# A change to a kernel

A Trainium2 kernel in Tile. Each change is traced through the code before it is run; then its result is given, and at the end why.

## The inputs

From the reference program:

~~~python
D_MODEL = 1024
BATCH = 1
SEQ = 512
DEPTH = 1
GRID_W = 64
CTX_LEN = 256
CONV_W = 1024
CONV_K = 3
N_HEADS = 16
HEAD_DIM = 64
ATTN_W = N_HEADS * HEAD_DIM
WIN_ROWS_MAX = 8
WIN_COLS = 16
ROPE_BASE = 10000.0
EPS = 1e-6
N_BRANCH = 2
IN_SIZES = [CONV_W] * 4 + [ATTN_W] * 4 + [D_MODEL] * N_BRANCH
IN_COLS = sum(IN_SIZES)
K_OFF = 4 * CONV_W + ATTN_W
V_END = 4 * CONV_W + 3 * ATTN_W
MEM_LEN = 256
N_DIFF_HEADS = 4
DIFF_V_DIM = 2 * HEAD_DIM
N_FOX_HEADS = 8
N_MEM_HEADS = 4
MEM_HEAD_DIM = D_MODEL // N_MEM_HEADS
D_FF = 4 * D_MODEL
N_BUCKETS = 32
MAX_DISTANCE = 128
Q_BLOCK = 128
DIFF_QK_W = N_DIFF_HEADS * 2 * HEAD_DIM
DIFF_V_W = N_DIFF_HEADS * DIFF_V_DIM
FOX_W = N_FOX_HEADS * HEAD_DIM
IN_SPLITS = [DIFF_QK_W, DIFF_QK_W, DIFF_V_W, FOX_W, FOX_W, FOX_W, N_FOX_HEADS, D_MODEL, D_MODEL]
IN_COLS_2 = int(sum(IN_SPLITS))
IN_OFFSETS = [int(v) for v in np.cumsum(IN_SPLITS)[:-1]]
_drawn_inputs = setup_inputs
def setup_inputs(seed=0):
    out = dict(first_inputs(seed))
    for name, value in second_inputs(seed + 1).items():
        if name != "x":
            out[name + "_2"] = value
    return out
def setup_inputs(seed=0):
    import zlib
    import numpy as np
    out = dict(_drawn_inputs(seed))
    spreads = {}
    factors = {'conv_b': 7.726,
     'rpb': 8.0,
     'lambda_q1_2': 8.0,
     'lambda_k1_2': 3.715,
     'lambda_q2_2': 3.159,
     'g_subln_2': 8.0,
     'g_mix_2': 3.924,
     'g_mem_q_2': 8.0,
     'g_mem_kv_2': 8.0,
     'g_mlp_2': 8.862,
     'g_final_2': 8.749}
    for name, (base, spread) in spreads.items():
        noise = np.random.default_rng([zlib.crc32(name.encode()), seed]).standard_normal(out[name].shape)
        drawn = base * np.exp(spread * noise) if base else spread * noise
        out[name] = __import__('jax').numpy.asarray(drawn.astype(out[name].dtype))
    for name, factor in factors.items():
        out[name] = (out[name] * factor).astype(out[name].dtype)
    return out
~~~

## The kernel

This version passes the check below. Parts that the changes do not touch are left out, as marked.

~~~python
import math
from collections import deque
from contextlib import ExitStack, contextmanager
import numpy as np
import concourse.bacc as bacc
import concourse.bass as bass
import concourse.tile as tile
from concourse import mybir
from concourse.bass_utils import run_bass_kernel_spmd
F32 = mybir.dt.float32
F32R = mybir.dt.float32r
AF = mybir.ActivationFunctionType
ALU = mybir.AluOpType
AX = mybir.AxisListType
PSUM = bass.MemoryType.PSUM
NEG = -1.0e30
EPS = 1e-6
SWAP16 = [i ^ 16 for i in range(32)]
C_BMOD, C_PREG, C_CW, C_CB, C_GKV, C_SUB = 0, 24, 32, 56, 64, 72
NCOL = 73
START = 6
LAG = 30
NORM = 24
EARLY = 2
def weight_order():
    o = []
    kv = [("wkvk", i) for i in range(8)] + [("wkvv", i) for i in range(8)]
    for i in range(16):
        o.append(("wmod", i))
        if i >= START:
            o.append(kv.pop(0))
    o += kv
    o += [("wv", i) for i in range(8)]
    for t in range(8):
        o += [("wink", t), ("winq", t)] + ([("winz", t)] if t < 6 else [])
    o += [("winz", 6), ("winz", 7)] + [("wmod", 16 + i) for i in range(8)]
    for t in range(8):
        o += [("winc", t), ("winx", t), ("winza", t), ("winb", t)]
    for t in range(8):
        o += [("wingb", t), ("woa", t), ("winga", t), ("woc", t)]
    o += [("wo", i) for i in range(8)]
    o += [("w2va", i) for i in range(4)] + [("w2vb", i) for i in range(4)]
    for t in range(4):
        o += [("w2qa", t), ("w2ka", t)]
    for t in range(4):
        o += [("w2qb", t), ("w2kb", t)]
    for t in range(EARLY):
        o += [("w2ga", t), ("w2gb", t)]
    for t in range(EARLY):
        o += [("wdf", t)]
    for t in range(EARLY, 8):
        o += [("w2ga", t), ("w2gb", t), ("wdf", t)]
    o += [("wo2", i) for i in range(8)]
    o += [("wqm", i) for i in range(8)]
    o += [("wom", i) for i in range(8)]
    for half in range(2):
        o += [("w1", 16 * half + i) for i in range(16)]
        o += [("w2", 16 * half + i) for i in range(16)]
    return o
class Net:
    def __init__(self, ctx, tc, I, out):
        self.tc, self.nc, self.I, self.out = tc, tc.nc, I, out
        self.stack = ctx
        self.cst = self.pool("cst", 1)
        self.wr = self.pool("wr", 2)
        self.wh = self.pool("wh", 4)
# ... lines 67 to 72 left out
        self.tps = self.pool("tps", 2, space=PSUM)
        self.dr = self.pool("dr", 1, space=bass.MemoryType.DRAM)
        self.order = weight_order()
        self.pos = self.loaded = self.conved = 0
        self.raw, self.conv = {}, {}
        self.gens = deque()
        self.later = []
        self.done = 0
        self.cnt = 0
        self.pn = 4
        self.lo_pool = 0
    def pool(self, name, bufs, **kw):
        return self.stack.enter_context(self.tc.tile_pool(name=name, bufs=bufs, **kw))
    @contextmanager
    def scope(self):
        old = self.stack
        with ExitStack() as st:
            self.stack = st
            yield
        self.stack = old
    def t(self, pool, shape, name, dt=F32R):
        return pool.tile(list(shape), dt, tag=name, name=name)
    def big(self, name):
        return self.px.tile([128, 2, 8, 512], F32R, tag="x", name=name)
    def s(self, name="s", shape=(128, 512), dt=F32):
        return self.psb.tile(list(shape), dt, tag="s", name=name)
    def m(self, shape=(128, 8), name="m", dt=F32):
        return self.pm.tile(list(shape), dt, tag="m", name=name)
    def accp(self):
        return self.acc.tile([128, 512], F32, tag="acc", name="acc")
    def sp(self):
        return self.sps.tile([128, 512], F32, tag="sp", name="sp")
    def tp(self):
        return self.tps.tile([128, 512], F32, tag="tp", name="tp")
    def matmul(self, *args, **kw):
        return self.tc.keep_in_program_order(self.nc.tensor.matmul(*args, **kw))
    def transpose(self, *args):
        return self.tc.keep_in_program_order(self.nc.tensor.transpose(*args))
    def after(self, n, fn):
        self.later.append((self.done + n, fn))
    def pump(self, n=1):
        self.done += n
        due = [e for e in self.later if e[0] <= self.done]
        self.later = [e for e in self.later if e[0] > self.done]
        for _, fn in due:
            fn()
        self.cnt += n
        while self.cnt >= self.pn:
            self.cnt -= self.pn
            self.step()
    def step(self):
        if self.gens:
            try:
                next(self.gens[0])
            except StopIteration:
                self.gens.popleft()
    def flush(self):
        due, self.later = self.later, []
        for _, fn in due:
            fn()
    def drain(self):
        self.flush()
        while self.gens:
            self.step()
    def pipeline(self, items, stages, lags, ready):
        todo, flight, tick = deque(items), [], 0
        while todo or flight:
            idle = True
            if todo and ready(todo[0]):
                flight.append([todo.popleft(), tick, 0])
            for f in list(flight):
                while f[2] < len(stages) and tick - f[1] >= lags[f[2]]:
                    r = stages[f[2]](f[0])
                    f[2] += 1
                    if r is False:
                        continue
                    if r is not None:
                        yield from r
                    idle = False
                    yield
                if f[2] == len(stages):
                    flight.remove(f)
            tick += 1
            if idle:
                yield
    def ahead(self, load, conv):
        n = len(self.order)
        while self.loaded < min(load, n):
            name, i = self.order[self.loaded]
            if self.loaded < 32:
                t = self.t(self.p0, (128, 1024), "f", F32)
            else:
                t = self.t(self.wr, (128, 1024), "wr", F32)
            self.nc.sync.dma_start(t, self.I[name][i])
            self.raw[self.loaded] = t
            self.loaded += 1
        while self.conved < min(conv, n):
            t = self.raw.pop(self.conved)
            h, l = self.t(self.wh, (128, 1024), "wh"), self.t(self.wl, (128, 1024), "wl")
            self.nc.scalar.copy(h, t)
            e = self.nc.gpsimd if self.lo_pool and self.conved % self.lo_pool == 0 else self.nc.vector
            e.tensor_tensor(l, t, h.bitcast(F32), ALU.subtract)
            self.conv[self.conved] = (h, l)
            self.conved += 1
    def get(self, name, i, look=2):
        assert self.order[self.pos] == (name, i), (self.order[self.pos], name, i)
        p = self.pos
        self.ahead(p + 1, p + 1)
        self.ahead(p + 1 + look, p + 1 + look)
        self.ahead(p + (3 if p >= 32 else 5) + look, 0)
        self.pos += 1
        return self.conv.pop(p)
    def mm3(self, ps, wh, wl, xh, xl, first, last):
        mm = self.matmul
        mm(ps, wh, xh, start=first, stop=False)
        mm(ps, wh, xl, start=False, stop=False)
        mm(ps, wl, xh, start=False, stop=last)
        self.pump(3 if xh.shape[-1] > 256 else 1.5)
    def f_mm(self, ps, w, X, n0, n1, k0=0):
        wh, wl = (t.rearrange("p (k f) -> p k f", k=8) for t in w)
        K = len(X)
        for k in range(K):
            self.mm3(ps, wh[:, k0 + k], wl[:, k0 + k], X[k][:, 0, n0:n1], X[k][:, 1, n0:n1], k == 0, k == K - 1)
    def f_unit(self, name, i, X):
        w = self.get(name, i)
        ps = self.accp()
        self.f_mm(ps, w, X, 0, 512)
        return ps
    def f_units_split(self, units, X, evicts):
        ws = [self.get(*u, look=0) for u in units]
        ps = [self.accp() for _ in units]
        for half in range(2):
            n0 = 256 * half
            if half:
                self.flush()
            for u in range(len(units)):
                self.f_mm(ps[u][:, n0 : n0 + 256], ws[u], X, n0, n0 + 256)
        for u in range(len(units)):
            evicts[u](ps[u])
    def t_phase(self, names, L, evict, tail=1):
        n = len(names)
        accs = [self.accp() for _ in range(4)]
        K = 2 * n
        def part(c, w, u):
            wh, wl = (t.rearrange("p (k f) -> p k f", k=2) for t in w)
            mm = self.matmul
            for i in range(2):
                k = 2 * u + i
                xh, xl = (L[k][:, j, 128 * c : 128 * c + 128] for j in range(2))
                mm(accs[c], xh, wh[:, i], start=k == 0, stop=False)
                mm(accs[c], xh, wl[:, i], start=False, stop=False)
                mm(accs[c], xl, wh[:, i], start=False, stop=k == K - 1)
                self.pump(3)
        for u in range(n - tail):
            w = self.get(*names[u])
            for c in range(4):
                part(c, w, u)
        ws = [self.get(*names[u], look=0) for u in range(n - tail, n)]
        for c in range(4):
            if c == 3:
# ... lines 233 to 236 left out
    def rstd(self, ms, n):
        r = self.m((128, 8), "rstd")[:, :n]
        self.nc.gpsimd.tensor_scalar(r, ms, 1.0, EPS, ALU.mult, ALU.add)
        self.nc.gpsimd.tensor_tensor(r, r, self.nhalf[:, :n], ALU.pow)
        return r
    def hilo(self, dh, dl, src, scale=None):
        nc = self.nc
        if scale is None:
            nc.scalar.copy(dh, src)
            nc.vector.tensor_tensor(dl, src, dh.bitcast(F32), ALU.subtract)
        else:
            nc.scalar.activation(dh, src, AF.Copy if isinstance(scale, float) else AF.Identity, scale=scale)
            nc.vector.scalar_tensor_tensor(dl, src, scale, dh.bitcast(F32), ALU.mult, ALU.subtract)
    def transposes(self, ps, src, n):
        for j in range(n):
            self.transpose(ps[:, 128 * j : 128 * j + 128], src[:, 128 * j : 128 * j + 128], self.ident)
    def norm_to_f(self, c, x, gB, X):
# ... lines 254 to 260 left out
        for h in range(2):
            sl = slice(512 * h, 512 * h + 512)
            nc.vector.scalar_tensor_tensor(xn[h], x[:, sl], r, gB[:, sl], ALU.mult, ALU.mult)
        def turn():
            for h in range(2):
                t = self.tp()
                self.transposes(t, xn[h], 4)
                sl = (slice(4 * h, 4 * h + 4), slice(128 * c, 128 * c + 128))
                self.hilo(X[:, 0, sl[0], sl[1]], X[:, 1, sl[0], sl[1]], t.rearrange("p (k n) -> p k n", k=4))
        self.after(NORM, turn)
    def bcast(self, pool, name, n=1024):
        t = self.t(pool, (128, 1024), "gB", F32)
        self.nc.sync.dma_start(t[:, :n], self.I[name].to_broadcast([128, n]))
        return t
# ... lines 275 to 315 left out
        nc, I = self.nc, self.I
        t = lambda shape, name, dt=F32: self.t(self.cst, shape, name, dt)
        self.cond = t([128, 16], "cond")
# ... lines 319 to 339 left out
    def col(self, j):
        return self.colv[:, j : j + 1]
    def phase0(self):
        nc, I = self.nc, self.I
# ... lines 344 to 352 left out
        nc.scalar.activation(cm, self.cond, AF.Tanh, scale=0.5)
# ... lines 354 to 359 left out
        def load_x():
            i = len(xs)
            if i < 6:
                x = f4()
                nc.sync.dma_start(x, I["xp"][i] if i < 4 else I["ctx"][i - 4])
                xs.append(x)
        def scaled(x):
            xn = f4()
            ms = self.m((128, 8), "ms")
            nc.scalar.activation(xn, x, AF.Square, scale=1 / 32, accum_out=ms[:, 0:1])
            r = self.rstd(ms[:, 0:1], 1)
            nc.vector.tensor_scalar(x, x, r, None, ALU.mult)
            return x
        MT = [memT[k // 2][:, k % 2] for k in range(8)]
        msb = []
        st = {}
        def mod_unit(i):
            b, kk = divmod(i, 4)
            wh, wl = (t.rearrange("p (k f) -> p k f", k=2) for t in self.get("wmod", i))
            if kk == 0:
                st["mp"] = self.accp()
            mp = st["mp"]
            for j in range(2):
                k = 2 * kk + j
                self.matmul(mp[0:4, :], self.m4[:, k, 0:4], wh[:, j], start=k == 0, stop=False)
                self.matmul(mp[0:2, :], self.m4[:, k, 0:2], wl[:, j], start=False, stop=k == 7)
            if kk == 3:
                mb = self.s("msb", (4, 512))
                nc.scalar.copy(mb, mp[0:4, :])
                msb.append(mb)
        self.mod_unit, self.msb = mod_unit, msb
        def memk(i):
            ps = self.accp()
            self.f_mm(ps[:, :256], self.get("wkvk", i), MT, 0, 256)
            kf = self.s("kf", (128, 2, 256), F32R)
            self.hilo(kf[:, 0], kf[:, 1], ps[:, :256])
            nc.sync.dma_start(self.km_d[i // 2][:, i % 2], kf.bitcast(F32))
# ... lines 397 to 415 left out
        done = []
        for x in mem:
            scaled(x)
        def mem_turn():
            for c in range(2):
                xn = mem[c]
                for k4 in range(2):
                    t = self.tp()
                    self.transposes(t, xn[:, 512 * k4 : 512 * k4 + 512], 4)
                    for j in range(4):
                        k = 4 * k4 + j
                        T = memT[k // 2]
                        self.hilo(T[:, k % 2, 0, 128 * c : 128 * c + 128], T[:, k % 2, 1, 128 * c : 128 * c + 128],
                                  t[:, 128 * j : 128 * j + 128], self.col(C_GKV + k))
# ... lines 430 to 448 left out
        A = self.t(self.cst, [128, 8, 2], "A", F32)
# ... lines 450 to 454 left out
        for k in range(8):
            for src, e, dst, n in ((done[0:4], 0, self.hT[k], 4), (done[4:6], 1, self.hc[k], 2)):
# ... lines 457 to 460 left out
                N = 128 * n
# ... lines 462 to 468 left out
    def bias_tables(self):
# ... lines 470 to 474 left out
        R = self.s("rpb")[0:16, 0:465].rearrange("h (r j) -> h r j", r=15)
        nc.gpsimd.dma_start(R, self.I["rpb"])
        T = [self.t(self.p1, (16, 4, 31, 8), "f", F32) for _ in range(2)]
# ... lines 478 to 487 left out
    def strips(self, rb, oh):
        nc = self.nc
        ps = self.tp()
        self.matmul(ps[0:4, :], rb, oh, start=True, stop=True)
        f = self.t(self.p1, (4, 640), "f", F32)
        nc.vector.tensor_scalar(f[:, 0:512], ps[0:4, :], -1.0, None, ALU.mult)
        nc.vector.memset(f[:, 512:640], -NEG)
        nc.sync.dma_start(self.strip_d, f.unsqueeze(1).to_broadcast([4, 128, 640]))
# ... lines 496 to 521 left out
    def rope(self, ps, rotate=0):
        nc = self.nc
        u, r, w = self.s("u"), self.s("r"), self.s("w")
        nc.vector.tensor_tensor(u, ps, self.cos, ALU.mult)
        nc.vector.stream_shuffle(r, ps, SWAP16)
        nc.gpsimd.tensor_tensor(r, r, self.sin, ALU.mult)
        n = 512 - rotate
        nc.gpsimd.tensor_tensor(w[:, 0:n], u[:, rotate:512], r[:, rotate:512], ALU.add)
        if rotate:
            nc.gpsimd.tensor_tensor(w[:, n:512], u[:, 0:rotate], r[:, 0:rotate], ALU.add)
        return w
    def stack_q(self, pool, src, scale):
        nc = self.nc
        q = self.t(pool, (128, 2, 512), "q")
        for j in range(2):
            b, o = slice(64 * j, 64 * j + 64), slice(64 - 64 * j, 128 - 64 * j)
            nc.scalar.activation(q[b, j], src[b], AF.Copy, scale=scale)
            nc.vector.scalar_tensor_tensor(q[o, j], src[b], scale, q[b, j].bitcast(F32), ALU.mult, ALU.subtract)
        return q
    def stack_k(self, pool, src, n, name):
        nc = self.nc
        k, l = self.t(pool, (128, 2, n), name), self.t(pool, (128, n), name + "l")
        for j in range(2):
            b, o = slice(64 * j, 64 * j + 64), slice(64 - 64 * j, 128 - 64 * j)
            nc.scalar.copy(k[b, j], src[b])
            nc.scalar.copy(k[o, j], src[b])
            nc.vector.tensor_tensor(l[b], src[b], k[b, j].bitcast(F32), ALU.subtract)
        return k, l
    def scores2(self, s, q, j, cols, kk, kl):
        b = slice(64 * j, 64 * j + 64)
        self.matmul(s, q[:, j, cols], kk, start=True, stop=False)
        self.matmul(s, q[b, j, cols], kl, start=False, stop=True)
    def softmax(self, s, bias, N):
        nc = self.nc
        P = self.s("P")
        mx = self.m((128, 4), "mx")
        nc.vector.tensor_tensor_reduce(P[:, :N], s[:, :N], bias, 1.0, -NEG, ALU.add, ALU.min, mx[:, 0:1])
        nc.scalar.activation(P[:, :N], P[:, :N], AF.Exp, scale=-1.0, bias=mx[:, 0:1], accum_out=mx[:, 1:2])
        nc.vector.reciprocal(mx[:, 2:3], mx[:, 1:2])
        nc.gpsimd.tensor_scalar(P[:, :N], P[:, :N], mx[:, 2:3], 1.0, ALU.mult, ALU.mult)
        return P
    def pv2(self, o, v, PT, cols, blocks, first=False, last=False, parts=(0, 1)):
        for e in parts:
            P = PT[:, e].rearrange("p c i n -> p (c i) n")[:, blocks]
            self.matmul(o[:, cols], v, P, start=first and e == parts[0], stop=last and e == parts[-1])
    def pv_out(self, w, o, j):
        b = slice(64 * j, 64 * j + 64)
        self.nc.scalar.copy(w[b], o[64:128])
        self.nc.vector.tensor_tensor(w[b], o[0:64], w[b], ALU.add)
    def silu2(self, ps):
        z = self.s("z")
        self.nc.scalar.activation(z, ps, AF.Tanh, scale=0.5)
        self.nc.vector.scalar_tensor_tensor(z, z, 1.0, ps, ALU.add, ALU.mult)
        return z
    def phase_attn(self):
        nc = self.nc
        ppt, pp, pc = self.pool("ppt", 2), self.pool("pp", 2), self.pool("pc2", 1)
# ... lines 579 to 584 left out
        st, zs = {}, {}
        items = [dict(t=t, j=j, c=c) for t in range(8) for j in range(2) for c in range(4)]
        def scores(it):
            t, j, c = it["t"], it["j"], it["c"]
            h = 2 * t + j
# ... lines 590 to 599 left out
            else:
                two = lambda x: x.rearrange("p (t n) -> p t n", n=128)[:, 0:4:3]
                self.scores2(s[:, 0:256], q, j, cols, two(kk[:, j]), two(kl[b]))
            self.scores2(s[:, 256:512], q, j, cols, ck[:, j], cl[b])
            it["P"] = self.softmax(s, bias[h % 2][:, c // 3], 512)
        def trans(it):
            h, c = 2 * it["t"] + it["j"], it["c"]
            tp = self.tp()
            self.transposes(tp, it.pop("P"), 4)
            d = [st["PT", h][:, e, c].rearrange("p i n -> p (i n)") for e in range(2)]
            self.hilo(d[0], d[1], tp)
        def pv(it):
            return pv_head(it["t"], it["j"]) if it["c"] == 3 else False
        def pv_head(t, j):
            v = st[t][3]
            PT = st.pop(("PT", 2 * t + j))
            o = self.accp()
            c = lambda a, n=1: slice(128 * a, 128 * (a + n))
            V = lambda kt: v[:, kt, j]
            self.pv2(o, V(4), PT, c(0, 4), slice(2, 16, 4), first=True)
            self.pv2(o, V(1), PT, c(0, 2), slice(1, 5, 3))
            self.pv2(o, V(2), PT, c(1, 2), slice(5, 9, 3))
            yield
            self.pv2(o, V(3), PT, c(2, 2), slice(9, 14, 4))
            self.pv2(o, V(0), PT, c(0), slice(0, 1))
            self.pv2(o, V(0), PT, c(3), slice(12, 13))
            self.pv2(o, V(5), PT, c(0, 4), slice(3, 16, 4), last=True)
            if j == 0:
                st["w", t] = self.s("w")
            self.pv_out(st["w", t], o, j)
            if j == 0:
                return
            while t not in zs:
                yield
            w, z = st.pop(("w", t)), zs.pop(t)
            nc.vector.scalar_tensor_tensor(z[:, 64:512], w[:, 0:448], 0.5, z[:, 64:512], ALU.mult, ALU.mult)
            nc.vector.scalar_tensor_tensor(z[:, 0:64], w[:, 448:512], 0.5, z[:, 0:64], ALU.mult, ALU.mult)
            p = self.t(pc, (128, 2, 512), "pB")
            self.hilo(p[:, 0], p[:, 1], z)
            nc.sync.dma_start(self.pB_d[t], p.bitcast(F32))
            del st[t]
        self.gens.append(self.pipeline(items, [scores, trans, pv], [0, 2, 3], lambda it: it["t"] in st))
        self.pn = 3.7
        self.lo_pool = 0
        for t in range(8):
            v = self.t(pp, (128, 6, 2, 128), "v")
            nc.sync.dma_start(v.bitcast(F32), self.v_d[:, :, 2 * t : 2 * t + 2].rearrange("k p h e -> p k h e"))
            w = self.get("wink", t)
            ps, pk = self.accp(), self.accp()
            self.f_mm(ps, w, self.hT, 0, 512)
            u = self.rope(ps)
            self.f_mm(pk[:, :256], w, self.hc, 0, 256)
# ... lines 652 to 654 left out
            q = self.stack_q(pp, u, -0.125)
            self.after(LAG, lambda t=t, e=(q, k, kc, v): st.__setitem__(t, e))
            if t < 6:
                zs[t] = self.silu2(self.f_unit("winz", t, self.hT))
        for t in (6, 7):
            zs[t] = self.silu2(self.f_unit("winz", t, self.hT))
        for i in range(8):
            self.mod_unit(16 + i)
            self.pump(6)
        for b in range(2):
            ps = self.tp()
            self.matmul(ps, self.sel[0:4, 2:130], self.msb[b][0:4, :], start=True, stop=True)
            sl = slice(512 * b, 512 * b + 512)
            bB, gB = self.s("bB"), self.s("pgB")
            nc.sync.dma_start(bB, self.I["bgt"][:, sl].to_broadcast([128, 512]))
            nc.sync.dma_start(gB, self.I["postg"][:, sl].to_broadcast([128, 512]))
            nc.vector.tensor_tensor(bB, ps, bB, ALU.add)
            nc.vector.tensor_tensor(self.G[:, sl], bB, gB, ALU.mult)
        self.drain()
        self.pn = 4
        self.lo_pool = 0
    def phase_conv(self):
        nc = self.nc
        pab, pu = self.pool("pab", 8), self.pool("pu", 1)
        self.pA, self.pB = ([self.t(pab, (128, 2, 512), n) for _ in range(8)] for n in ("pA", "pB"))
        for t in range(8):
            nc.sync.dma_start(self.pB[t].bitcast(F32), self.pB_d[t])
        for t in range(8):
            ps = self.f_unit("winc", t, self.hT)
            cc = self.s("cc")
            nc.scalar.copy(cc, ps)
            ps = self.f_unit("winx", t, self.hT)
            u = self.t(pu, (128, 528), "u", F32)
            nc.vector.tensor_tensor(u[:, 8:520], ps, cc, ALU.mult)
            nc.vector.tensor_copy(u[:, 0:1], self.zero[:, 0:1])
            nc.vector.tensor_copy(u[:, 1:8], u[:, 512:519])
            nc.vector.tensor_copy(u[:, 520:527], u[:, 9:16])
            nc.vector.tensor_copy(u[:, 527:528], self.zero[:, 0:1])
            v = self.s("v")
            nc.gpsimd.tensor_scalar(v, u[:, 0:512], self.col(C_CW + t), self.col(C_CB + t), ALU.mult, ALU.add)
            nc.vector.scalar_tensor_tensor(v, u[:, 8:520], self.col(C_CW + 8 + t), v, ALU.mult, ALU.add)
            nc.vector.scalar_tensor_tensor(v, u[:, 16:528], self.col(C_CW + 16 + t), v, ALU.mult, ALU.add)
            z = self.silu2(self.f_unit("winza", t, self.hT))
            ps = self.f_unit("winb", t, self.hT)
            nc.vector.tensor_tensor(z, ps, z, ALU.mult)
            nc.gpsimd.tensor_tensor(z, z, v, ALU.mult)
            self.hilo(self.pA[t][:, 0], self.pA[t][:, 1], z, 0.5)
    def phase_merge(self):
        nc = self.nc
        def gated(t, gname, wname, X):
            ps = self.f_unit(gname, t, self.hT)
            g = self.s("g")
            nc.scalar.activation(g, ps, AF.Tanh, scale=0.5)
            ps = self.f_unit(wname, t, X)
            nc.vector.scalar_tensor_tensor(g, g, 1.0, ps, ALU.add, ALU.mult)
            return g
# ... lines 711 to 718 left out
    def res_phase(self, name, L, in_d, gname, out_d, post=None):
# ... lines 720 to 729 left out
        X = self.big("X")
        def ev0(c, ps):
            if post is None:
                nc.vector.tensor_tensor(xin[c][:, 0:512], ps, xin[c][:, 0:512], ALU.add)
                return
            y0[c] = self.s("y0")
            mss[c] = self.m((128, 8), "mss")
            nc.scalar.activation(y0[c], ps, AF.Square, scale=1 / 32, accum_out=mss[c][:, 0:1])
            nc.vector.tensor_copy(y0[c], ps)
# ... lines 739 to 756 left out
    def forget(self):
# ... lines 758 to 769 left out
        nc.vector.tensor_scalar(f, ps[0:8, :], bf, None, ALU.add)
        nc.vector.scalar_tensor_tensor(e, f, -1.0, f, ALU.mult, ALU.max)
        nc.scalar.activation(e, e, AF.Exp, scale=-1.0)
        nc.vector.tensor_scalar(z, e, 2.0, None, ALU.add)
# ... lines 774 to 785 left out
        self.cq = self.t(self.pq2, (128, 32), "cq", F32)
        def turn():
            tp = self.tp()
            for c in range(4):
                self.transpose(tp[:, 8 * c : 8 * c + 8], z[:, 128 * c : 128 * c + 128], self.ident[0:8, 0:8])
            nc.vector.tensor_copy(self.cq, tp[:, 0:32])
        self.after(100, turn)
    def block2_proj(self):
        nc, I = self.nc, self.I
        p2, pp, ppt = self.pool("p2", 4), self.pool("pp2", 3), self.pool("ppt2", 1)
        self.pq2 = self.pool("pq2", 1)
        lv = self.s("lam", (128, 256))
        nc.sync.dma_start(lv, I["lam"].to_broadcast([128, 256]))
# ... lines 799 to 812 left out
        for h in range(4):
            src = bass.AP(tensor=self.strip_d.tensor, offset=self.strip_d.offset + h * 128 * 640 + 127,
                          ap=[[639, 128], [1, 512]])
            if h % 2 == 0:
                sb = self.t(self.py, (128, 2, 512), "sv", F32)
            sl = sb[:, h % 2]
            nc.sync.dma_start(sl, src)
            strip.append(sl)
        va = [self.t(self.py, (128, 2, 512), "sv", F32) for _ in range(2)]
        Va = [va[c // 2][:, c % 2] for c in range(4)]
        self.yf = []
        Vb = [self.t(p2, (128, 8, 2, 64), "vb") for _ in range(4)]
        def ev_b(c, ps):
            self.hilo(Vb[c][:, :, 0], Vb[c][:, :, 1], ps.rearrange("p (h d) -> p h d", d=64))
        self.t_phase([("w2va", i) for i in range(4)], self.h2, lambda c, ps: nc.scalar.copy(Va[c], ps), tail=4)
        self.t_phase([("w2vb", i) for i in range(4)], self.h2, ev_b, tail=1)
        st, S = {}, {}
        def d_scores(it):
            h, c = it["h"], it["c"]
            q, (kk, kl) = st["d", h]
            N = 128 * (c + 1)
            mx, sm = self.m((128, 4), "mx"), self.m((128, 4), "sm")
            Ps = []
            for m in range(2):
# ... lines 837 to 839 left out
                P = self.s("P")
# ... lines 841 to 853 left out
        def d_trans(it):
            n = it["c"] + 1
            tp = self.tp()
            self.transposes(tp, it.pop("P"), n)
            PT = it["PT"] = self.s("PT")
            nc.scalar.copy(PT[:, : 128 * n], tp[:, : 128 * n])
        def d_pv(it):
            h, c = it["h"], it["c"]
            if c == 0:
                S["O", h] = self.accp()
            O = S["O", h]
            PT = it.pop("PT")
            for i in range(c + 1):
                self.matmul(O[:, 128 * c : 128 * c + 128], PT[:, 128 * i : 128 * i + 128],
                                 Va[i][:, 128 * h : 128 * h + 128], start=i == 0, stop=i == c)
            if c == 3:
# ... lines 870 to 878 left out
                nc.vector.tensor_tensor(On.rearrange("p (c d) -> p c d", c=4), O.rearrange("p (c d) -> p c d", c=4),
                                        ss[:, 0:4].unsqueeze(2).to_broadcast([128, 4, 128]), ALU.mult)
        def d_fin(it):
            if "On" not in it:
                return False
            tp = self.tp()
            self.transposes(tp, it.pop("On"), 4)
            y = self.yd[it["h"]]
            self.hilo(y[:, 0], y[:, 1], tp, gs)
            del st["d", it["h"]]
        def x_bias(it):
            t, j, c = it["t"], it["j"], it["c"]
            h = 2 * t + j
            if c == 0:
                nr = S["n", h] = self.s("cum")
                nc.sync.dma_start(nr, self.cum_d[h : h + 1, :].to_broadcast([128, 512]))
                nd = S["nd", h] = self.s("cumd")
                nc.gpsimd.tensor_tensor(nd.rearrange("p (c n) -> p c n", c=4), nr.rearrange("p (c n) -> p c n", c=4),
                                        tri.unsqueeze(1).to_broadcast([128, 4, 128]), ALU.add)
            D = it["D"] = self.s("D")
            cq = self.cq[:, 8 * c + h : 8 * c + h + 1]
            if c:
                nc.gpsimd.tensor_scalar(D[:, : 128 * c], S["n", h][:, : 128 * c], -1.0, cq, ALU.mult, ALU.add)
            sl = slice(128 * c, 128 * c + 128)
            nc.gpsimd.tensor_scalar(D[:, sl], S["nd", h][:, sl], -1.0, cq, ALU.mult, ALU.add)
            if c == 3:
                del S["n", h], S["nd", h]
            return False
        def x_scores(it):
            t, j, c = it["t"], it["j"], it["c"]
            q, (kk, kl) = st["x", t]
            N = 128 * (c + 1)
            if c == 0:
                S["PT", 2 * t + j] = self.t(ppt, (128, 2, 4, 4, 128), "PT")
            b = slice(64 * j, 64 * j + 64)
            s = self.sp()
            self.scores2(s[:, :N], q, j, slice(128 * c, 128 * c + 128), kk[:, j, 0:N], kl[b, 0:N])
            it["P"] = self.softmax(s, it.pop("D")[:, :N], N)
        def x_trans(it):
            h, c = 2 * it["t"] + it["j"], it["c"]
            N = 128 * (c + 1)
            tp = self.tp()
            self.transposes(tp, it.pop("P"), c + 1)
            d = [S["PT", h][:, e, c].rearrange("p i n -> p (i n)")[:, :N] for e in range(2)]
            self.hilo(d[0], d[1], tp[:, :N])
        def x_pv(it):
            if it["c"] < 3:
                return False
            t, j = it["t"], it["j"]
            h = 2 * t + j
            PT = S.pop(("PT", h))
            o = self.accp()
            V = lambda kt: Vb[kt][:, h].rearrange("p e d -> p (e d)")
            self.pv2(o, V(0), PT, slice(0, 512), slice(0, 16, 4), first=True, parts=(0,))
            for kt in range(1, 4):
                self.pv2(o, V(kt), PT, slice(128 * kt, 512), slice(5 * kt, 16, 4))
            self.pv2(o, V(0), PT, slice(0, 512), slice(0, 16, 4), last=True, parts=(1,))
            if j == 0:
                S["w", t] = self.s("w")
            self.pv_out(S["w", t], o, j)
            if j == 1:
                y = self.t(self.py, (128, 2, 512), "sv")
                self.yf.append(y)
                self.hilo(y[:, 0], y[:, 1], S.pop(("w", t)))
                del st["x", t]
        di = [dict(h=h, c=c) for h in range(4) for c in range(4)]
        xi = [dict(t=t, j=j, c=c) for t in range(4) for j in range(2) for c in range(4)]
        self.gens.append(self.pipeline(di, [d_scores, d_trans, d_pv, d_fin], [0, 2, 3, 4], lambda it: ("d", it["h"]) in st))
        self.gens.append(self.pipeline(xi, [x_bias, x_scores, x_trans, x_pv], [0, 1, 3, 4], lambda it: ("x", it["t"]) in st))
        def qk(pre, kind):
            for t in range(4):
                q = self.stack_q(pp, self.f_unit(pre[0], t, self.h2), -0.125)
                k = self.stack_k(pp, self.f_unit(pre[1], t, self.h2), 512, "k")
                self.after(LAG, lambda t=t, e=(q, k): st.__setitem__((kind, t), e))
                if kind == "d" and t == 0:
                    self.forget()
        qk(("w2qa", "w2ka"), "d")
        qk(("w2qb", "w2kb"), "x")
        self.tg = []
        for t in range(EARLY):
            self.tg.append(self.gates(t))
        self.drain()
    def gates(self, t):
        g = self.t(self.ptg, (128, 1024), "tg", F32)
        for i, name in enumerate(("w2ga", "w2gb")):
            ps = self.f_unit(name, t, self.h2)
            self.nc.scalar.activation(g[:, 512 * i : 512 * i + 512], ps, AF.Tanh, scale=0.5)
        return g
    def block2_out(self):
# ... lines 968 to 970 left out
        def merge(t):
            g = self.tg[t]
            w = self.get("wdf", t)
            pd, pf = self.accp(), self.accp()
            self.f_mm(pd, w, self.yd, 0, 512)
            self.f_mm(pf, w, self.yf, 0, 512, k0=4)
            nc.vector.scalar_tensor_tensor(g[:, 0:512], g[:, 0:512], 1.0, pd, ALU.add, ALU.mult)
            nc.vector.scalar_tensor_tensor(g[:, 512:1024], g[:, 512:1024], 1.0, pf, ALU.add, ALU.mult)
            nc.gpsimd.tensor_tensor(g[:, 0:512], g[:, 0:512], g[:, 512:1024], ALU.add)
            p = self.t(pmg, (128, 2, 512), "mg2")
            self.hilo(p[:, 0], p[:, 1], g[:, 0:512], 0.5)
            mg.append(p)
        for t in range(EARLY):
            merge(t)
        for t in range(EARLY, 8):
            self.tg.append(self.gates(t))
            merge(t)
        self.h2 = self.tg = self.yd = self.yf = None
        self.h3 = self.res_phase("wo2", mg, self.x1_d, "gmemq", self.x2_d)
    def mem_attn(self):
        nc = self.nc
        pkv, pq, ppt = self.pool("pkv", 2), self.pool("pqm", 5), self.pool("pptm", 2)
        K, V = [], []
# ... lines 994 to 1001 left out
        st = {}
        def scores(it):
# ... lines 1004 to 1018 left out
            P = it["P"] = self.s("P")
# ... lines 1020 to 1025 left out
        def trans(it):
            tp = self.tp()
            P = it.pop("P")
            for kt in range(2):
                for i in range(2):
                    self.transpose(tp[:, 256 * kt + 128 * i : 256 * kt + 128 * i + 128],
                                        P[:, 256 * i + 128 * kt : 256 * i + 128 * kt + 128], self.ident)
            PT = it["PT"] = self.t(ppt, (128, 2, 512), "PT")
            self.hilo(PT[:, 0], PT[:, 1], tp)
        def pv(it):
            h, c2 = it["h"], it["c2"]
            PT = it.pop("PT")
            o = self.tp()
            for f in range(2):
                for kt in range(2):
                    vh, vl = (V[h][:, kt, e, 128 * f : 128 * f + 128] for e in range(2))
                    ph, pl = (PT[:, e, 256 * kt : 256 * kt + 256] for e in range(2))
                    of = o[:, 256 * f : 256 * f + 256]
                    self.matmul(of, vh, ph, start=kt == 0, stop=False)
                    self.matmul(of, vh, pl, start=False, stop=False)
                    self.matmul(of, vl, ph, start=False, stop=kt == 1)
            for f in range(2):
                d = self.mo[2 * h + f]
# ... lines 1049 to 1053 left out
        def set_q(ps):
            q = self.t(pq, (128, 2, 512), "qm")
            self.hilo(q[:, 0], q[:, 1], ps, 1 / 16)
            qs.append(q)
            if len(qs) == 2:
                st[set_q.h] = (qs[0], qs[1])
                qs.clear()
                set_q.h += 1
        set_q.h = 0
        items = [dict(h=h, c2=c2) for h in range(4) for c2 in range(2)]
        n = 3
        self.f_units_split([("wqm", i) for i in range(n)], self.h3, [set_q] * n)
        self.gens.append(self.pipeline(items, [scores, trans, pv], [0, 2, 3], lambda it: it["h"] in st))
        self.pn = 6
        for i in range(n, 8):
            set_q(self.f_unit("wqm", i, self.h3))
        self.h3 = None
        self.drain()
        self.pn = 4
    def mlp(self):
        nc = self.nc
        px, pa, pg = self.pool("px3", 4), self.pool("pa2", 17), self.pool("pgf", 1)
        gF = self.bcast(pg, "gfinal")
        x = []
        for c in range(4):
            t = self.t(px, (128, 1024), "x3", F32)
            nc.sync.dma_start(t, self.x3_d[c])
            x.append(t)
        mss = [self.m((128, 8), "mss") for _ in range(4)]
        def act(ps, a2):
            r = self.s("r")
            nc.scalar.activation(r, ps, AF.Relu)
            nc.gpsimd.tensor_tensor(r, r, r, ALU.mult)
            t = self.t(pa, (128, 2, 512), "a2")
            self.hilo(t[:, 0], t[:, 1], r)
            a2.append(t)
        for half in range(2):
            a2 = []
            j0 = 0
            if half == 0:
                j0 = 3
                self.f_units_split([("w1", i) for i in range(j0)], self.h4, [lambda ps: act(ps, a2)] * j0)
            for i in range(j0, 16):
                act(self.f_unit("w1", 16 * half + i, self.h4), a2)
            if half == 1:
                self.h4 = None
            for nh in range(2):
                sl = slice(512 * nh, 512 * nh + 512)
                def ev(c, ps):
                    nc.vector.tensor_tensor(x[c][:, sl], ps, x[c][:, sl], ALU.add)
                    if half == 0:
                        return
                    j = self.s("sq")
                    nc.scalar.activation(j, x[c][:, sl], AF.Square, scale=1 / 32, accum_out=mss[c][:, nh : nh + 1])
                    if nh == 0:
                        return
                    ms = mss[c]
                    nc.gpsimd.tensor_tensor(ms[:, 2:3], ms[:, 0:1], ms[:, 1:2], ALU.add)
                    r = self.rstd(ms[:, 2:3], 1)
                    for e in range(2):
                        s2 = slice(512 * e, 512 * e + 512)
                        nc.vector.scalar_tensor_tensor(x[c][:, s2], x[c][:, s2], r, gF[:, s2], ALU.mult, ALU.mult)
                        nc.sync.dma_start(self.out[c][:, s2], x[c][:, s2])
                self.t_phase([("w2", 16 * half + 8 * nh + i) for i in range(8)], a2, ev, tail=4 if half and nh else 1)
def fpack(w):
    n = w.shape[1] // 128
    return np.ascontiguousarray(w.reshape(8, 128, n, 128).transpose(2, 1, 0, 3)).reshape(n, 128, 1024)
def tpack(w):
    kk, nh = w.shape[0] // 256, w.shape[1] // 512
    return np.ascontiguousarray(w.reshape(kk, 2, 128, nh, 512).transpose(3, 0, 2, 1, 4)).reshape(nh * kk, 128, 1024)
def columns(v):
    return v.reshape(-1, 128).T
def layout(d):
    d = {k: np.asarray(v) for k, v in d.items()}
    A = {}
# ... lines 1129 to 1177 left out
    A["cos"] = np.tile(np.cos(ang).astype(f), (2, 1))
    A["sin"] = np.tile((np.sin(ang) * sign).astype(f), (2, 1))
# ... lines 1180 to 1187 left out
def trace(nc, ins, out):
    with tile.TileContext(nc) as tc, ExitStack() as ctx:
        Net(ctx, tc, ins, out).build()
def kernel(**inputs):
    arrays = layout(inputs)
    nc = bacc.Bacc("TRN2", target_bir_lowering=False, num_devices=1)
    ins = {n: nc.dram_tensor(n, a.shape, mybir.dt.from_np(a.dtype), kind="ExternalInput").ap() for n, a in arrays.items()}
    out = nc.dram_tensor("out", (4, 128, 1024), F32, kind="ExternalOutput").ap()
    trace(nc, ins, out)
    r = run_bass_kernel_spmd(nc, [arrays], core_ids=[0])
    return r.results[0]["out"].reshape(1, 512, 1024)
~~~

## The check

Each version is built for the chip and then run in the instruction-level simulator with its race detector on. The run must end, and the outputs must be finite and agree with the reference within bounds. A version can fail by a data race, a semaphore race, a deadlock, NaN or inf, wrong values, a read of memory that it has not written, or a refusal by the build. The simulator fills memory that was never written with NaN and refuses most reads of bytes that still belong to an earlier tile. Tile gives a tile its slot at its first write; tiles of one tag take their slots in the order in which the code first writes them, while other ready work may be reordered; a deadlock over slots is found when the kernel is built.

## Change 1, to the kernel above

~~~diff
--- before.py
+++ after.py
@@ -19,8 +19,12 @@
 C_BMOD, C_PREG, C_CW, C_CB, C_GKV, C_SUB = 0, 24, 32, 56, 64, 72
 NCOL = 73
 START = 6
-LAG = 30
-NORM = 24
+LAG = 6.5
+NORM = 5.0
+PN = 0.85
+SM = 4.0
+TR = 1.8
+DEPTH = 4
 EARLY = 2
 def weight_order():
     o = []
@@ -77,9 +81,8 @@
         self.raw, self.conv = {}, {}
         self.gens = deque()
         self.later = []
-        self.done = 0
-        self.cnt = 0
-        self.pn = 4
+        self.pn = PN
+        self.now = self.last = self.dense = 0.0
         self.lo_pool = 0
     def pool(self, name, bufs, **kw):
         return self.stack.enter_context(self.tc.tile_pool(name=name, bufs=bufs, **kw))
@@ -104,22 +107,25 @@
         return self.sps.tile([128, 512], F32, tag="sp", name="sp")
     def tp(self):
         return self.tps.tile([128, 512], F32, tag="tp", name="tp")
-    def matmul(self, *args, **kw):
-        return self.tc.keep_in_program_order(self.nc.tensor.matmul(*args, **kw))
+    def matmul(self, out, lhsT, rhs, **kw):
+        n = out.free_size() / 2400
+        self.now += max(0.107, n) if rhs.dtype == F32R else 2 * max(0.107, 2 * n)
+        return self.tc.keep_in_program_order(self.nc.tensor.matmul(out, lhsT, rhs, **kw))
     def transpose(self, *args):
+        self.now += 0.109
         return self.tc.keep_in_program_order(self.nc.tensor.transpose(*args))
-    def after(self, n, fn):
-        self.later.append((self.done + n, fn))
-    def pump(self, n=1):
-        self.done += n
-        due = [e for e in self.later if e[0] <= self.done]
-        self.later = [e for e in self.later if e[0] > self.done]
+    def after(self, us, fn):
+        self.later.append((self.now + us, fn))
+    def pump(self):
+        due = [e for e in self.later if e[0] <= self.now]
+        self.later = [e for e in self.later if e[0] > self.now]
         for _, fn in due:
             fn()
-        self.cnt += n
-        while self.cnt >= self.pn:
-            self.cnt -= self.pn
+        self.dense += self.now - self.last
+        while self.dense >= self.pn:
+            self.dense -= self.pn
             self.step()
+        self.last = self.now
     def step(self):
         if self.gens:
             try:
@@ -132,18 +138,21 @@
             fn()
     def drain(self):
         self.flush()
-        while self.gens:
+        self.until(lambda: not self.gens)
+    def until(self, cond):
+        while not cond():
+            t = self.now
             self.step()
+            if self.now == t:
+                self.now += 0.2
     def pipeline(self, items, stages, lags, ready):
-        todo, flight, tick = deque(items), [], 0
+        todo, flight = deque(items), []
         while todo or flight:
             idle = True
-            if todo and ready(todo[0]):
-                flight.append([todo.popleft(), tick, 0])
             for f in list(flight):
-                while f[2] < len(stages) and tick - f[1] >= lags[f[2]]:
+                while f[2] < len(stages) and self.now - f[1] >= lags[f[2]]:
                     r = stages[f[2]](f[0])
-                    f[2] += 1
+                    f[1], f[2] = self.now, f[2] + 1
                     if r is False:
                         continue
                     if r is not None:
@@ -152,7 +161,12 @@
                     yield
                 if f[2] == len(stages):
                     flight.remove(f)
-            tick += 1
+            if todo and len(flight) < DEPTH and ready(todo[0]):
+                it = todo.popleft()
+                stages[0](it)
+                flight.append([it, self.now, 1])
+                idle = False
+                yield
             if idle:
                 yield
     def ahead(self, load, conv):
@@ -187,7 +201,7 @@
         mm(ps, wh, xh, start=first, stop=False)
         mm(ps, wh, xl, start=False, stop=False)
         mm(ps, wl, xh, start=False, stop=last)
-        self.pump(3 if xh.shape[-1] > 256 else 1.5)
+        self.pump()
     def f_mm(self, ps, w, X, n0, n1, k0=0):
         wh, wl = (t.rearrange("p (k f) -> p k f", k=8) for t in w)
         K = len(X)
@@ -222,7 +236,7 @@
                 mm(accs[c], xh, wh[:, i], start=k == 0, stop=False)
                 mm(accs[c], xh, wl[:, i], start=False, stop=False)
                 mm(accs[c], xl, wh[:, i], start=False, stop=k == K - 1)
-                self.pump(3)
+                self.pump()
         for u in range(n - tail):
             w = self.get(*names[u])
             for c in range(4):
@@ -638,10 +652,12 @@
             self.hilo(p[:, 0], p[:, 1], z)
             nc.sync.dma_start(self.pB_d[t], p.bitcast(F32))
             del st[t]
-        self.gens.append(self.pipeline(items, [scores, trans, pv], [0, 2, 3], lambda it: it["t"] in st))
-        self.pn = 3.7
+            st["done", t] = True
+        self.gens.append(self.pipeline(items, [scores, trans, pv], [0, SM, TR], lambda it: it["t"] in st))
+        self.pn = PN
         self.lo_pool = 0
         for t in range(8):
+            self.until(lambda: t < 2 or ("done", t - 2) in st)
             v = self.t(pp, (128, 6, 2, 128), "v")
             nc.sync.dma_start(v.bitcast(F32), self.v_d[:, :, 2 * t : 2 * t + 2].rearrange("k p h e -> p k h e"))
             w = self.get("wink", t)
@@ -660,7 +676,7 @@
             zs[t] = self.silu2(self.f_unit("winz", t, self.hT))
         for i in range(8):
             self.mod_unit(16 + i)
-            self.pump(6)
+            self.pump()
         for b in range(2):
             ps = self.tp()
             self.matmul(ps, self.sel[0:4, 2:130], self.msb[b][0:4, :], start=True, stop=True)
@@ -671,7 +687,7 @@
             nc.vector.tensor_tensor(bB, ps, bB, ALU.add)
             nc.vector.tensor_tensor(self.G[:, sl], bB, gB, ALU.mult)
         self.drain()
-        self.pn = 4
+        self.pn = PN
         self.lo_pool = 0
     def phase_conv(self):
         nc = self.nc
@@ -789,7 +805,7 @@
             for c in range(4):
                 self.transpose(tp[:, 8 * c : 8 * c + 8], z[:, 128 * c : 128 * c + 128], self.ident[0:8, 0:8])
             nc.vector.tensor_copy(self.cq, tp[:, 0:32])
-        self.after(100, turn)
+        self.after(24, turn)
     def block2_proj(self):
         nc, I = self.nc, self.I
         p2, pp, ppt = self.pool("p2", 4), self.pool("pp2", 3), self.pool("ppt2", 1)
@@ -886,6 +902,7 @@
             y = self.yd[it["h"]]
             self.hilo(y[:, 0], y[:, 1], tp, gs)
             del st["d", it["h"]]
+            S["done"] = S.get("done", 0) + 1
         def x_bias(it):
             t, j, c = it["t"], it["j"], it["c"]
             h = 2 * t + j
@@ -903,9 +920,9 @@
             nc.gpsimd.tensor_scalar(D[:, sl], S["nd", h][:, sl], -1.0, cq, ALU.mult, ALU.add)
             if c == 3:
                 del S["n", h], S["nd", h]
-            return False
         def x_scores(it):
             t, j, c = it["t"], it["j"], it["c"]
+            x_bias(it)
             q, (kk, kl) = st["x", t]
             N = 128 * (c + 1)
             if c == 0:
@@ -941,12 +958,14 @@
                 self.yf.append(y)
                 self.hilo(y[:, 0], y[:, 1], S.pop(("w", t)))
                 del st["x", t]
+                S["done"] += 1
         di = [dict(h=h, c=c) for h in range(4) for c in range(4)]
         xi = [dict(t=t, j=j, c=c) for t in range(4) for j in range(2) for c in range(4)]
-        self.gens.append(self.pipeline(di, [d_scores, d_trans, d_pv, d_fin], [0, 2, 3, 4], lambda it: ("d", it["h"]) in st))
-        self.gens.append(self.pipeline(xi, [x_bias, x_scores, x_trans, x_pv], [0, 1, 3, 4], lambda it: ("x", it["t"]) in st))
+        self.gens.append(self.pipeline(di, [d_scores, d_trans, d_pv, d_fin], [0, SM + 1, TR, 2 * TR], lambda it: ("d", it["h"]) in st))
+        self.gens.append(self.pipeline(xi, [x_scores, x_trans, x_pv], [0, SM, TR], lambda it: ("x", it["t"]) in st))
         def qk(pre, kind):
             for t in range(4):
+                self.until(lambda: S.get("done", 0) >= t + (4 if kind == "x" else 0) - 2)
                 q = self.stack_q(pp, self.f_unit(pre[0], t, self.h2), -0.125)
                 k = self.stack_k(pp, self.f_unit(pre[1], t, self.h2), 512, "k")
                 self.after(LAG, lambda t=t, e=(q, k): st.__setitem__((kind, t), e))
@@ -1063,13 +1082,13 @@
         items = [dict(h=h, c2=c2) for h in range(4) for c2 in range(2)]
         n = 3
         self.f_units_split([("wqm", i) for i in range(n)], self.h3, [set_q] * n)
-        self.gens.append(self.pipeline(items, [scores, trans, pv], [0, 2, 3], lambda it: it["h"] in st))
-        self.pn = 6
+        self.gens.append(self.pipeline(items, [scores, trans, pv], [0, SM, TR], lambda it: it["h"] in st))
+        self.pn = PN
         for i in range(n, 8):
             set_q(self.f_unit("wqm", i, self.h3))
         self.h3 = None
         self.drain()
-        self.pn = 4
+        self.pn = PN
     def mlp(self):
         nc = self.nc
         px, pa, pg = self.pool("px3", 4), self.pool("pa2", 17), self.pool("pgf", 1)
~~~

### Trace

1. Hunks in order.
 - Constants: `LAG`, `NORM` become times; `PN`, `SM`, `TR`, `DEPTH` are new.
 - `__init__`: `now`, `last`, `dense` replace `done`, `cnt`.
 - `matmul`/`transpose`/`after`/`pump`: a modelled clock decides when deferred functions and generator steps are traced; touches the order of PE work on tags `acc`, `sp`, `tp`, `s`.
 - `drain`/`until`: step until a condition holds, adding 0.2 when nothing moved.
 - `pipeline`: lag counted from the previous stage, at most 4 items in flight, first stage at admission.
 - `mm3`, `t_phase`, mod loop: `pump()` without a count.
 - `phase_attn`: `st["done", t]`, new lags, wait before `v`, `q`, `k` of tile t (pool `pp`, 2).
 - `forget`: `after(24, turn)` for `self.cq`.
 - `block2_proj`: `S["done"]`, `x_bias` called inside `x_scores`, new lags, wait in `qk` (pool `pp2`, 3; `ppt2`, 1).
 - `mem_attn`: new lags; tags `PT` (2 slots) and `tp` (2 slots).

2. New signature. Does every call fit `matmul(self, out, lhsT, rhs, **kw)`? `mm(ps, wh, xh, start=...)`, `mp[0:4, :], self.m4[...], wh[:, j]` and the `pv2` calls all give three positionals. The instruction issued has the same arguments. `out.free_size()` and `rhs.dtype` only read properties; whether the objects carry `free_size` is a builder matter that no printed line contradicts.

3. Clock units. A 512-column matmul adds 512/2400 = 0.213, so an `mm3` adds 0.64 and a unit of 8 adds 5.12. The old count was 3 per `mm3`: `LAG` 30 was 10 of them, 6.4, now 6.5. `NORM` 24 was 8 of them, 5.12, now 5.0.

4. Does a norm `turn` still come before its reader? `f_units_split` half 0 reads columns 0:256, i.e. c = 0 and 1, and `flush()` runs only before half 1. With a tail of 4, one c of `t_phase` is 8 pumps, 5.12. A turn registered after c = 1 is due at +5.0 and fires at the last pump of c = 2, as the old count of 24 did. c = 2 fires in c = 3, and c = 3 is left to the flush. The eviction lines in `t_phase` and part of `norm_to_f` are left out; the printed arithmetic keeps the old order with 0.12 to spare.

5. `until` does not run `self.later`. Can it wait for an entry that was never registered? At attn t = 2 the condition is `("done", 0) in st`, which needs `st[0]`. That was deferred by 6.5 after `stack_q` of t = 0; winz of 0 adds 5.12 and wink of 1 another 5.12, so it fired. At t = 7, `("done", 5)` needs `st[5]`, registered during winz 5 and wink 6. `pv_head` also waits `while t not in zs`; `zs[5]` is set at t = 5 because `t < 6`. Tiles 6 and 7 are never waited for before their `silu2` lines. No build-time loop results.

6. Slots of `pp`. With two slots, tile t of `v`, `q` and `k` needs tile t-2 released. `st["done", t]` is set after the last `pv_head` matmuls of j = 1, so all PE readers of t-2 are traced before the new writes. This is stricter than before.

7. Block 2 waits. d: t = 2 needs 0, t = 3 needs 1. x: t = 0 needs 2, t = 3 needs 5. `S["done"]` counts `d_fin` bodies (once per head, since others return at `"On" not in it`) and x tiles at j = 1. `done >= 5` needs x tile 0, whose `("x", 0)` was registered while t = 1 ran. Three slots in `pp2` hold t, t-1, t-2. `S["done"] += 1` in `x_pv` follows four `d_fin`, because `gens[0]` is the d pipeline; the key exists.

8. `self.cq` is written only in `turn`. After `forget` at t = 0, d units for t = 1, 2, 3 add at least 30.7, above 24, before any x unit. `x_bias`, now inside `x_scores`, reads it only once `("x", 0)` is in `st` and the d generator is exhausted. Written first.

9. `x_bias` moved. It sets `S["n", h]` at c = 0 and deletes at c = 3; items enter in order, so c = 1 and 2 find it. `it["D"]` is popped in the same call, so fewer `D` tiles of tag `s` live at once.

10. `stages[0](it)` ignores the return value. `x_scores` and the printed part of attn `scores` hold no `yield`; parts of `scores` and `d_scores` are left out.

11. PT of block 2 has one slot. Can head h+1 be transposed before `x_pv` of head h? Dense run, steps about 0.85 plus the stage: c0..c3 scored at 0.3, 1.5, 2.7, 3.9; transposed at 5.1, 6.2, 7.4, 8.7; c0' scored at 9.8; pv at 10.65, before c0' is transposed. Later, in fast stepping, scores near 14.55 (c3), 16.1 (c0'), 19.1 (c1'), 20.5 (c2') give trans c3 near 18.9, trans c0' near 20.1, pv near 20.8. So one transpose of h+1 can be traced ahead of pv(h).

12. Does that close a cycle? The `hilo` of c0' waits for the PT slot and holds one `tp`. The PE order then has pv(h), which reads only the old PT, `Vb` and an `acc` tile; it needs no `tp`. It runs, releases PT, and the `hilo` follows. A cycle would need three transposes of h+1 before pv(h): two `tp` slots held, the third blocking PE. That requires s(c2') − s(c3) below about 1.8; the traced spacing is near 6. A tight clump starting exactly at c3 is not excluded, but the trips worked do not produce it.

13. `mem_attn`: PT has 2 slots, and `pv` also takes `o = self.tp()`. Four items transposed before the first pv would leave both `tp` slots and both PT slots held: a deadlock. Can four be there? One head (2 items) becomes ready per two units, 10.2 of dense time. Item 0 scored near 2.6, transposed 7.5, pv near 9.4; item 1 transposed near 11.8. Thirty steps cover the 18 actions of heads 0 to 2; `drain` then holds only items 6 and 7. Two PT slots suffice.

14. Attention phase: `ppt` has 2 slots and at most four items are in flight, so at most two heads. The count of live `P` tiles of tag `s` rises to 4 from about 2 or 3; the `psb` slot count is in left-out lines, while `zs` and the operands are now bounded by `until`. Tag `s` remains the unresolved margin.

15. d pipeline: flights hold a `P`, a `PT` or an `On`, at most 4, like the old four-stage spread. `O` is taken at c = 0 and evicted at c = 3 in item order, since oldest flights run first and equal lags preserve order.

16. Weighing. No operand, address or semaphore changes; only trace order moves, and Tile derives waits from it. Wrong values could come from a reader traced before its writer, closed in steps 4 and 8. The riskiest new access is the write of PT for head h+1 ahead of `x_pv` of head h, closed by pv needing no `tp`. The remaining danger is a slot deadlock over `s` or a clump in block 2. A pass is the forecast.

Verdict before the run: it passes the check (chance of passing: 69 in 100).

### Result

The version deadlocked.

~~~text
DeadlockException: Deadlock detected!
Tile PT_8873 (needed by I-8953, InstTensorCopy from kernel.py::259) is waiting for a slot of tag 'PT' (without tag= or offset=, a tile's tag is its name) of pool 'ppt2' (bufs=1); all of that tag's slots are held by PT_8727.
Tile tp_8977 (needed by I-8978, InstMatmult from kernel.py::116) is waiting for a slot of tag 'tp' (without tag= or offset=, a tile's tag is its name) of pool 'tps' (bufs=2); all of that tag's slots are held by tp_8951, tp_8958.
Tile wh_9166 (needed by I-9168, InstTensorCopy from kernel.py::186) is waiting for a slot of tag 'wh' (without tag= or offset=, a tile's tag is its name) of pool 'wh' (bufs=4); all of that tag's slots are held by wh_8800, wh_8895, wh_8967, wh_9072.
Tile wr_9170 (needed by I-9171, InstDMACopy from kernel.py::180) is waiting for a slot of tag 'wr' (without tag= or offset=, a tile's tag is its name) of pool 'wr' (bufs=2); all of that tag's slots are held by wr_8971, wr_9076.
If the tiles on a line above must be live at the same time, raise bufs= for their tag or give some of them another tag.
  line 1215, in kernel: trace(nc, ins, out)
  line 1208, in trace: with tile.TileContext(nc) as tc, ExitStack() as ctx:
~~~

## Trying a fix

PT_8873 is the next head's tile in `ppt2`, whose only slot PT_8727 holds. I-8953, a `hilo` copy, waits for it and keeps tp_8951; tp_8958 fills the second `tp` slot, so I-8978 blocks the tensor queue ahead of the `pv2` matmuls that would release PT_8727. The wh and wr waits follow. The new `for f in list(flight)` pass transposes c = 3, finds 1.8 not elapsed, then may transpose c = 0, 1, 2 of the next head, one per yield, before it returns to c = 3. So step 12's bound of 1.8 on the score spacing is too tight: the last needs only to be due at its own turn. The lag restart `f[1], f[2] = self.now, f[2] + 1` with four in flight opens this. A repair must hold `x_trans` until the previous head's `x_pv`; lags or `DEPTH` only shift it. `mem_attn` trusts timing for two PT slots likewise.

~~~diff
--- before.py
+++ after.py
@@ -146,10 +146,10 @@
             if self.now == t:
                 self.now += 0.2
-    def pipeline(self, items, stages, lags, ready):
+    def pipeline(self, items, stages, lags, ready, hold=lambda it, i: False):
         todo, flight = deque(items), []
         while todo or flight:
             idle = True
             for f in list(flight):
-                while f[2] < len(stages) and self.now - f[1] >= lags[f[2]]:
+                while f[2] < len(stages) and self.now - f[1] >= lags[f[2]] and not hold(f[0], f[2]):
                     r = stages[f[2]](f[0])
                     f[1], f[2] = self.now, f[2] + 1
@@ -963,5 +963,6 @@
         xi = [dict(t=t, j=j, c=c) for t in range(4) for j in range(2) for c in range(4)]
         self.gens.append(self.pipeline(di, [d_scores, d_trans, d_pv, d_fin], [0, SM + 1, TR, 2 * TR], lambda it: ("d", it["h"]) in st))
-        self.gens.append(self.pipeline(xi, [x_scores, x_trans, x_pv], [0, SM, TR], lambda it: ("x", it["t"]) in st))
+        self.gens.append(self.pipeline(xi, [x_scores, x_trans, x_pv], [0, SM, TR], lambda it: ("x", it["t"]) in st,
+                                       lambda it, i: i == 1 and ("PT", 2 * it["t"] + it["j"] - 1) in S))
         def qk(pre, kind):
             for t in range(4):
@@ -1083,5 +1084,6 @@
         n = 3
         self.f_units_split([("wqm", i) for i in range(n)], self.h3, [set_q] * n)
-        self.gens.append(self.pipeline(items, [scores, trans, pv], [0, SM, TR], lambda it: it["h"] in st))
+        self.gens.append(self.pipeline(items, [scores, trans, pv], [0, SM, TR], lambda it: it["h"] in st,
+                                       lambda it, i: i == 1 and sum("PT" in x for x in items) >= 2))
         self.pn = PN
         for i in range(n, 8):
~~~

`x_pv` pops `("PT", h)` from `S` before any transpose of head h+1 is traced, so no `tp` slot waits for a PT whose readers come later. The c = 3 item of head h is never held by its own head, and `until` keeps advancing the clock, so tracing ends. In `mem_attn` at most two PT tiles are live. Held items keep their `P` longer, at most three beside `n`, `nd` and `w`; the slot count of tag `s` is not printed and is the main risk, with later phases unproven. Chance of passing: 82 in 100.

The patched version passed the check.

The run confirms that the two holds together remove the deadlock and let the build and the check finish; the patched version was not run on a chip. The patch cures the fault. It gives up transposing ahead of `x_pv`, though one or two would fit, so "A repair must hold `x_trans`" is too strong: at most two such transposes is the bound. The message shows the slots and the blocked queue; that it all happens in one pass over the list is read from the code. No run tested the `mem_attn` hold alone. "The new" pass is an unchanged line. "lags or `DEPTH` only shift it" is false: `DEPTH` 3 leaves room for two next-head items beside c = 3.

## Why change 1 failed

The deciding rule is in the check's text and the code: a tile takes its slot at its first write, while `keep_in_program_order` fixes the tensor queue, so a transpose that has to wait for a slot may not stand in that queue ahead of the matmuls that the slot's release depends on.

Before the change the lags `[0, 1, 3, 4]` counted ticks from admission, one tick per pass. The next head's c = 0 transpose came no earlier than the pass of c3's `x_pv`, and the oldest item went first.

On a chip. The build stops while the instructions are being ordered, so no program exists and nothing reaches a chip.

The trace in hindsight. Step 12 named the right cycle, then dismissed it: "That requires s(c2') − s(c3) below about 1.8; the traced spacing is near 6."

It took c3's `x_pv` to be tried as soon as it is due. Yet every transpose that runs in a pass moves the clock on before the next item is tested, so scores roughly one step apart can be enough. The step also left the clump at c3 "not excluded", and step 16 still forecast a pass. Its "closed by pv needing no `tp`" is false: pv needs none itself, but a transpose queued ahead of it does.

Step 11's "one transpose of h+1" is too low: the message shows two `tp` tiles held and a third wanted.

Step 14's doubt about tag `s` is no shown fault; the patched version keeps that part of the change and passes.

To carry over. When a software pipeline's lags become times, check for each tag with few slots whether the passes over the in-flight list can issue so many stages of later owners, before the stage that frees a slot, that they block the queue this stage needs. A few issued ahead are harmless while the other slots they hold do not run out. Count passes and visits, not only when a stage falls due.
